# A change to a kernel

A Trainium2 kernel in raw Bass. Each change is traced through the code before it is run; then its result is given, and at the end why.

## The inputs

From the reference program:

~~~python
D_MODEL = 1024
BATCH = 1
SEQ = 512
DEPTH = 1
MIX_A = D_MODEL // 2
MIX_B = D_MODEL - MIX_A
CHUNK = 128
A_GROUPS = 4
A_GROUP_DIM = MIX_A // A_GROUPS
B_HEAD_DIM = 64
B_HEADS = MIX_B // B_HEAD_DIM
LORA_W = 64
LORA_A = 64
LORA_G = 160
RWKV_COLS = 3 * MIX_B + LORA_W + LORA_A + LORA_G
IN_COLS = 2 * MIX_A + RWKV_COLS
FFN_HIDDEN = ((8 * D_MODEL + 3 * 256 - 1) // (3 * 256)) * 256
ALPHA = (2 * DEPTH) ** 0.25
BETA = (8 * DEPTH) ** -0.25
LN_EPS = 1e-5
GN_EPS = 64e-5
D_MIX = D_MODEL
D_NSA = D_MIX // 2
D_CONV = D_MIX - D_NSA
HEAD_DIM = 64
N_HEADS = D_NSA // HEAD_DIM
N_KV = 2
REP = N_HEADS // N_KV
KV_W = N_KV * HEAD_DIM
N_GATES = 3 * N_HEADS
D_IN = D_NSA + 6 * KV_W + N_GATES + 3 * D_CONV
L_CMP = 32
S_CMP = 16
L_SLC = 64
N_SEL = 16
WINDOW = 512
Q_BLOCK = 128
CMP_HIDDEN = 256
CONV_W = 3
D_FF = 2816
N_BUCKETS = 32
MAX_DIST = 128
RMS_EPS = 1e-6
NEG = -1e30
FORCE_BONUS = 1e4
_drawn_inputs = setup_inputs
def setup_inputs(seed=0):
    out = dict(first_inputs(seed))
    for name, value in second_inputs(seed + 1).items():
        if name != "x":
            out[name + "_2"] = value
    return out
def setup_inputs(seed=0):
    import zlib
    import numpy as np
    out = dict(_drawn_inputs(seed))
    spreads = {}
    factors = {'b_ada': 2.867,
     'sg_ln_g': 8.0,
     'sg_ln_b': 38.459,
     'b_s': 4.264,
     'w_up': 7.739,
     'a0': 8.0,
     'k_k': 36.487,
     'k_a': 8.0,
     'lnx_g': 8.0,
     'lnx_b': 40.588,
     'pe_cmp_k_2': 3.769}
    for name, (base, spread) in spreads.items():
        noise = np.random.default_rng([zlib.crc32(name.encode()), seed]).standard_normal(out[name].shape)
        drawn = base * np.exp(spread * noise) if base else spread * noise
        out[name] = jnp.asarray(drawn.astype(out[name].dtype))
    for name, factor in factors.items():
        out[name] = (out[name] * factor).astype(out[name].dtype)
    return out
~~~

## The kernel

This version passes the check below. Parts that the changes do not touch are left out, as marked.

~~~python
import math
import numpy as np
import concourse.bass as bass
from concourse import mybir
F32 = mybir.dt.float32
F32R = mybir.dt.float32r
ACT = mybir.ActivationFunctionType
ALU = mybir.AluOpType
AX_X = mybir.AxisListType.X
P = 128
SEQ = 512
TT = SEQ // P
DM = 1024
KC = DM // P
# ... lines 15 to 20 left out
FFN = 2816
FT = FFN // P
# ... lines 23 to 27 left out
N_CMP = (SEQ - L_CMP) // S_CMP + 1
CMP_HID = 256
CMP_W = 32
# ... lines 31 to 56 left out
    half = (j // 16) == (i // 16)
# ... lines 58 to 69 left out
def weight_units():
# ... lines 71 to 96 left out
    units += [(f"down2_{n}", "w_ffn_down_2", 2 * n * P, 2, ((0, DM),)) for n in range(FT // 2)]
    return units
UNITS = weight_units()
UNIT_AT = {u[0]: n for n, u in enumerate(UNITS)}
UNIT_SIZE = [u[3] * sum(w for _, w in u[4]) for u in UNITS]
UNIT_START = [sum(UNIT_SIZE[:n]) for n in range(len(UNITS) + 1)]
# ... lines 103 to 109 stand in the diff
    def __init__(self, eng, own):
        self.eng, self.own, self.count, self.last = eng, own, {}, None
    def done(self, ins, sem=None):
        sem = self.own if sem is None else sem
# ... lines 114 to 118 left out
    def step(self, ins, sem=None):
        self.done(ins, sem)
        self.settle()
class Banks:
    def __init__(self):
        self.fills = [0] * 8
        self.drains = {"dve": [0] * 8, "act": [0] * 8}
        self.of = {}
        self.turn = 0
        self.shared = range(4, 8)
    def add(self, name, bank=None, dve=0, act=0, unit=None, ada=None):
        if bank is None:
            bank = self.shared[self.turn % len(self.shared)]
            self.turn += 1
        before = {e: self.drains[e][bank] for e in self.drains}
        if unit is None and ada is None:
            self.fills[bank] += 1
        self.drains["dve"][bank] += dve
        self.drains["act"][bank] += act
        after = {e: self.drains[e][bank] for e in self.drains}
        by = "filled" if unit is None and ada is None else "unit_used" if ada is None else "ada_used"
        count = {"filled": self.fills[bank], "unit_used": SPLIT_AT[UNIT_AT[unit]] + 1 if unit else 0, "ada_used": ada}[by]
        self.of[name] = (bank, count, before, after, by)
def plan_banks():
# ... lines 143 to 149 stand in the diff
    def dense_rows(name, last_unit, act=0):
        for t in range(TT):
            for j in range(2):
                b.add((name, t, j), 2 * t + j, dve=1, act=act, unit=last_unit if (t, j) == (TT - 1, 1) else None)
# ... lines 154 to 157 left out
    for name in W_IN1[:8]:
        dense(name, drains=[dict(dve=1, act=1)] * (1 if name == "lora1" else 2))
# ... lines 160 to 163 left out
    for name in ("pv0", "pv1", "pu0", "pu1"):
        dense(name, drains=[dict(act=1)] * 2)
# ... lines 166 to 168 left out
    for kind, *args in CHUNK_SCHEDULE:
        if kind == "stage":
            stage, p = args
            for name, drains in STAGE_BANKS[stage]:
                b.add((name[0], p, *name[1:]), **drains)
# ... lines 174 to 192 left out
        elif kind == "norm" and args[1] == 6:
            b.add(("yt", args[0]), act=1)
    b.shared = range(4, 8)
    def turned_halves(stage, **drains):
# ... lines 197 to 204 stand in the diff
        dense(f"up1_{m}", drains=[dict(act=1), dict(dve=1)])
    dense_rows("ff1", f"down1_{FT // 2 - 1}")
    plan_second(b, dense, dense_rows, turned_halves)
    return b.of
def plan_prep(b, p, part):
    for name, at, drain in (("z", 0, dict(act=1)), ("a", 0, dict(act=1)), ("kk", 6, dict(dve=1)),
                            ("bonus", 13, dict(dve=1)), ("g", 13, dict(act=1))):
# ... lines 212 to 256 left out
def chunk_schedule():
# ... lines 258 to 260 left out
        for n, (stage, q) in enumerate(STAGE_ORDER):
# ... lines 262 to 271 left out
    begun = [("out1", n, t, k) for n in range(2) for k in range(2) for t in range(TT - 1)]
    for n, step in enumerate(chain):
# ... lines 274 to 276 left out
        elif n % 2:
            order += begun[:1]
            begun = begun[1:]
    for part in range(7):
        order += [("norm", 2, part), ("norm", 3, part)]
        if part in (1, 2, 3, 4, 5):
            order += begun[:1]
            begun = begun[1:]
# ... lines 285 to 293 left out
FIRST_UNITS = ("cmp", "slc", "gates", "win", "q0", "q1")
# ... lines 295 to 308 left out
        dense(name, drains=FIRST_DRAINS[name])
# ... lines 310 to 320 left out
        dense(name, drains=[dict(act=1) if name[:2] == "cg" else dict(dve=1)] * 2)
# ... lines 322 to 332 left out
def build(nc, src, out):
# ... lines 334 to 344 left out
    def sem(name):
        return ctx.enter_context(nc.semaphore(name))
    raw = [place(f"raw{i}", [P, 2048])[0] for i in range(RAW)]
# ... lines 348 to 351 left out
    act_hi, _ = place("act_hi", [P, KC, SEQ], F32R)
    act_lo, _ = place("act_lo", [P, KC, SEQ], F32R)
    xres, _ = place("xres", [P, TT, DM])
    acc_at = byte["at"]
    acc, _ = place("acc", [P, 2 * DM])
# ... lines 357 to 364 left out
    mv, _ = place("mean_var", [P, TT, 2])
    rstd, _ = place("rstd", [P, TT])
# ... lines 367 to 445 left out
    gate = here("gate", [P, TT, 24])
# ... lines 447 to 478 left out
               "act": [sem(f"act_drained{i}") for i in range(8)]}
    raw_landed = [sem(f"raw_landed{i}") for i in range(RAW)]
    hi_ready, lo_ready, unit_used, ada_used = sem("hi_ready"), sem("lo_ready"), sem("unit_used"), sem("ada_used")
# ... lines 482 to 488 stand in the diff
                             "y_hi", "y_lo", "y_lo_last", "gates_ready", "var1", "root1", "xn2_ready", "affine2", "hid_hi_ready",
                             "hid_ready", "var2", "root2", "offset_ready", "ss3", "root3", "xn3_ready", "grow_ready", "strip_ready", "blk_ready", "hc_ready", "low_ready",
                             "zeroed", "cmp_scaled", "exp_done", "gate_ready", "o_ready", "upper_free", "y2_hi", "y2_lo", "squares_ready",
# ... lines 492 to 494 left out
    def bank(name):
        return banks[job(name)[0]]
    def claim(pe, name):
        b, _, before, _, _ = job(name)
# ... lines 499 to 506 left out
    def await_drained(eng, name, by):
        b, _, _, after, _ = job(name)
        eng.wait_ge(drained[by][b], after[by])
    def await_part(eng, name, by, n):
        b, _, before, _, _ = job(name)
# ... lines 512 to 514 left out
    def drained_at(name, by):
        b, _, _, after, _ = job(name)
        return drained[by][b], after[by]
    def drain(name, by):
        return drained[by][job(name)[0]]
    def raw_ready(eng, n):
        eng.wait_ge(raw_landed[n % RAW], 16 * (n // RAW + 1))
# ... lines 522 to 525 left out
    def tok(t):
        return slice(t * P, (t + 1) * P)
# ... lines 528 to 538 left out
    row2_a, a2 = place("row2_a", [P, DM], F32, e1 - FT * SEQ * 4)
    row2_b, a2 = place("row2_b", [P, DM], F32, a2)
    def second_act(act, a, convert, affine_half, square_x, root_x, scaled_x):
# ... lines 542 to 546 left out
        def turned(name, values):
# ... lines 548 to 555 left out
        def compress(kv):
# ... lines 557 to 565 left out
            else:
                for n in range(2 * N_KV):
                    rows = slice(CMP_W * n, CMP_W * n + N_CMP)
                    a.done(act.activation(vc4[rows, n, :], b[rows, HD * n:HD * n + HD], ACT.Copy),
                           drain(("compressed", kv), "act"))
        for name in FIRST_UNITS:
# ... lines 572 to 574 left out
            if name in ("cmp", "q0", "q1"):
                for j in range(2):
# ... lines 577 to 580 left out
                    for g in range(N_KV):
                        rows = head_of(g)
# ... lines 583 to 638 left out
        for k in range(PAIRS):
            await_full(act, ("turn_o", k))
            a.done(act.activation(act_hi[:, k, :], bank(("turn_o", k))[:], ACT.Copy), drain(("turn_o", k), "act"))
        act.dma_start(row3[:], src["mix_post"].partition_broadcast(P)).then_inc(load["rows3"], 16)
# ... lines 643 to 653 left out
        for half in range(2):
# ... lines 655 to 668 left out
        for m in range(FT):
            convert()
            name = f"up2_{m}"
            pair = [acc[:, SEQ * (2 * (m % 2) + j):SEQ * (2 * (m % 2) + j) + SEQ] for j in range(2)]
# ... lines 673 to 680 left out
        for n in range(FT // 2):
            if n < FT // 2 - 2:
                convert()
            if n == 0:
                await_full(act, (f"up2_{FT - 1}", 1))
                act.dma_start(row4[:], src["ffn_post"].partition_broadcast(P)).then_inc(load["rows4"], 16)
# ... lines 687 to 693 stand in the diff
            pe_at = COLS["pe_" + kv]
            if j:
                await_full(dve, ("raw_hidden", "k"))
            for g in range(N_KV):
                rows = slice(HD * g, HD * g + HD)
                x = kvc[rows, j, :].rearrange("p (m l o) -> p o l m", l=8, o=2)
# ... lines 700 to 705 left out
        def low_queries(name):
            for j in range(2):
                await_drained(dve, (name, j), "act")
                for g in range(N_KV):
                    h = 2 * int(name[1]) + j + REP * g
                    d.done(V.scalar_tensor_tensor(out=q2[head_of(1 - g), h, :], in0=bank((name, j))[head_of(g), :],
                                                  scalar=-(HD ** -0.5), in1=q2[head_of(g), h, :].bitcast(F32),
                                                  op0=ALU.mult, op1=ALU.subtract), drain((name, j), "dve"))
        def low_keys(name, keys):
            await_drained(dve, (name, 0), "act")
            for g in range(N_KV):
                for half in (g, 1 - g):
                    d.done(V.tensor_tensor(keys[1][head_of(half), g, :], bank((name, 0))[head_of(g), :],
                                           keys[0][head_of(g), g, :].bitcast(F32), ALU.subtract), drain((name, 0), "dve"))
# ... lines 720 to 730 left out
        d.done(V.tensor_tensor(kc2[1][:, :, 0:N_CMP], bank(("compressed", "k"))[:, 0:N_KV * N_CMP].rearrange("p (g n) -> p g n", g=N_KV),
                               kc2[0][:, :, 0:N_CMP].bitcast(F32), ALU.subtract), drain(("compressed", "k"), "dve"))
# ... lines 733 to 737 left out
        def lo_of_convolution(k):
            dve.wait_ge(S["y2_hi"], k + 1)
            tt(act_lo[:, 4 + k, :], bgT[:, k, :], act_hi[:, 4 + k, :].bitcast(F32), ALU.subtract, sem=S["y2_lo"])
# ... lines 741 to 776 left out
        for n, name in enumerate(SLOT_UNITS):
            for slot in slots_of(n):
# ... lines 779 to 796 left out
                if 0 <= slot - 1 < len(ITEMS):
# ... lines 798 to 805 left out
                    ts(weights4[:, item % 4:item % 4 + 1], weights4[:, item % 4:item % 4 + 1],
                       gate[:, i, 3 * h + part:3 * h + part + 1], sem=S["weight_ready"])
            if name[:2] == "xt":
                for j in range(2):
                    k = 2 * int(name[2]) + j
                    await_full(dve, (name, j))
                    tt(cgT[:, k, :], bank((name, j))[:], cgT[:, k, :], ALU.mult, sem=drain((name, j), "dve"))
            elif name[:2] == "bg":
# ... lines 814 to 816 left out
                for j in range(2):
                    k = 2 * int(name[2]) + j
                    await_full(dve, (name, j))
                    tt(bgT[:, k, :], bank((name, j))[:], bgT[:, k, :], ALU.mult, sem=drain((name, j), "dve"))
        for k in (2, 3):
            lo_of_convolution(k)
        for k in range(PAIRS):
            await_full(dve, ("turn_o", k))
            await_drained(dve, ("turn_o", k), "act")
            tt(act_lo[:, k, :], bank(("turn_o", k))[:], act_hi[:, k, :].bitcast(F32), ALU.subtract, sem=drain(("turn_o", k), "dve"))
        def add_rms(stage, e, t, row, between=()):
            dve.wait_ge(S["rms_root"], TT * e + t + 1)
            d.step(V.reciprocal(rstd[:, t:t + 1], rstd[:, t:t + 1]))
            halves = [slice(SEQ * j, SEQ * j + SEQ) for j in range(2)]
# ... lines 831 to 835 left out
            for j, h in enumerate(halves):
                tt(xres[:, t, h], xres[:, t, h], bank((stage, t, j))[:], ALU.add, sem=drain((stage, t, j), "dve"))
        def last_rows(t):
# ... lines 839 to 842 left out
            for j in range(2):
                name, h = ("ff2", t, j), slice(SEQ * j, SEQ * j + SEQ)
                if (t, j) == (TT - 1, 1):
                    stt(bank(name)[:], bank(name)[:], rstd[:, t:t + 1], row4[:, h], ALU.mult, ALU.mult)
                    tt(xres[:, t, h], xres[:, t, h], bank(name)[:], ALU.add, sem=drain(name, "dve"))
# ... lines 848 to 853 stand in the diff
            add_rms("mix2", 0, t, row3)
            add_rms("mix2", 0, u, row3, between=(t,))
            inverse_x(1, u)
            affine_lo_half("h4", half, "nfp")
        for m in range(FT):
            name = f"up2_{m}"
            pair = [acc[:, SEQ * (2 * (m % 2) + j):SEQ * (2 * (m % 2) + j) + SEQ] for j in range(2)]
# ... lines 861 to 868 left out
            tt(pair[1], pair[1], pair[0], ALU.mult, sem=S["prod2"])
            dve.wait_ge(S["hid2_hi"], m + 1)
            tt(hid_lo[:, m, :], pair[1], hid_hi[:, m, :].bitcast(F32), ALU.subtract, sem=S["hid2_lo"])
# ... lines 872 to 874 left out
    def second_pe(pe, three, next_unit, dense_feature, dense_token, dense_rows, dense_halves, fill):
        def compress_first(kv):
# ... lines 877 to 881 left out
            for l in range(L_CMP // 2):
                rows = head_of(l % 2)
                mm = pe.matmul(bank(("raw_hidden", kv))[rows, 0:CMP_HID], blk[:, l, :], w1[:, l, :], start=l < 2, stop=l >= L_CMP // 2 - 2)
            fill(("raw_hidden", kv), mm)
        def compress(kv):
            claim(pe, ("hidden", kv))
            await_drained(pe, ("raw_hidden", kv), "act")
            for half in range(2):
                for j in range(2):
                    kept = ident[:, HD * j:HD * j + HD].rearrange("p (g n) -> p g n", n=CMP_W)[:, :, 0:N_CMP]
                    mm = pe.matmul(bank(("hidden", kv))[:, 2 * N_CMP * half:2 * N_CMP * half + 2 * N_CMP], raw_hidden[:, P * half:P * half + P],
                                   kept, start=j == 0, stop=j == 1)
# ... lines 894 to 980 left out
        for k in range(PAIRS):
            claim(pe, ("turn_o", k))
            await_drained(pe, ("values", len(ITEMS) - 1), "dve")
            for t in range(TT):
                mm = pe.transpose(bank(("turn_o", k))[:, tok(t)], o[:, t, P * k:P * k + P], ident[:])
# ... lines 986 to 992 stand in the diff
        dense_rows("ff2", "down2", FT // 2, (hid_hi, hid_lo),
                   ready={n: (S["hid2_lo"], 2 * n + 2) for n in range(FT // 2)})
    block = ctx.enter_context(nc.Block())
    CHUNK_TILES = ((0, 1), (2, 3))
    def finish(sp):
        for t in range(TT - 1):
            sp.wait_ge(S["added"], 2 * t + 2)
            sp.dma_start(out[0, tok(t), :], xres[:, t, :]).then_inc(load["out"], 16)
        t = TT - 1
        sp.wait_ge(S["added"], 2 * t + 1)
        sp.dma_start(out[0, tok(t), 0:SEQ], xres[:, t, 0:SEQ]).then_inc(load["out"], 16)
        await_drained(sp, ("ff2", t, 1), "dve")
        sp.dma_start(out[0, tok(t), SEQ:DM], xres[:, t, SEQ:DM]).then_inc(load["out"], 16)
        sp.wait_ge(load["out"], 16 * (TT + 1))
# ... lines 1007 to 1013 stand in the diff
                m = n - RAW
                if m in SPLIT_AT:
                    sp.wait_ge(lo_ready, SPLIT_AT[m] + 1)
                else:
                    sp.wait_ge(ada_used, m + 1 - sum(1 for i in SPLIT_UNITS if i < m))
# ... lines 1019 to 1024 stand in the diff
                sp.dma_start(relb[0:N_BUCKETS, :], src["rel_bias_t"]).then_inc(load["rel"], 16)
                sp.dma_start(onehot[0:N_BUCKETS, :], const("onehot")[0:N_BUCKETS]).then_inc(load["rel"], 16)
                sp.dma_start(row_a[:], src["emb_ln_g"].partition_broadcast(P)).then_inc(load["rows0"], 16)
                sp.dma_start(row_b[:], src["emb_ln_b"].partition_broadcast(P)).then_inc(load["rows0"], 16)
            elif UNITS[n][0] == "k1":
                sp.dma_start(wup[:], src["lora_up"]).then_inc(load["masks"], 16)
                sp.dma_start(gup[:], src["g_up_pad"]).then_inc(load["masks"], 16)
                sp.dma_start(masks[:], const("mask_s")).then_inc(load["masks"], 16)
                sp.dma_start(mask_de[:], const("mask_de").rearrange("p (a b) -> p a b", a=2)).then_inc(load["masks"], 16)
                sp.dma_start(ident64[:], const("ident64")).then_inc(load["masks"], 16)
            elif UNITS[n][0] == "r0":
                sp.dma_start(up[:], const("up")).then_inc(load["gmlp"], 16)
                sp.dma_start(wsT[:], src["w_s_t"]).then_inc(load["gmlp"], 16)
                sp.dma_start(bs[:], src["b_s"].partition_broadcast(P)).then_inc(load["gmlp"], 16)
                sp.dma_start(sg_g[:], src["sg_ln_g"].partition_broadcast(P)).then_inc(load["gmlp"], 16)
                sp.dma_start(sg_b[:], src["sg_ln_b"].partition_broadcast(P)).then_inc(load["gmlp"], 16)
                sp.dma_start(bias4[:], src["b_gates"]).then_inc(load["bias"], 16)
# ... lines 1042 to 1046 left out
        def times(out, x, y, sem=None):
# ... lines 1048 to 1075 left out
    def _(pool):
        o = Order(pool, pool_step)
        def split(units):
            for n in units:
# ... lines 1080 to 1085 left out
                pool.tensor_tensor(wlo[i % SPLIT][:, :size], raw[n % RAW][:, :size], whi[i % SPLIT][:, :size],
                                   ALU.subtract).then_inc(lo_ready, 1)
# ... lines 1088 to 1108 left out
        for t in range(TT):
            for j in range(2):
                if (t, j) != (TT - 1, 1):
                    h, at = slice(SEQ * j, SEQ * j + SEQ), DM * (t % 2) + SEQ * j
                    await_drained(pool, ("ff2", t, j), "dve")
                    o.step(pool.tensor_tensor(xres[:, t, h], xres[:, t, h], acc[:, at:at + SEQ], ALU.add), S["added"])
    @block.scalar
    def _(act):
        a = Order(act, act_step)
        at = [0]
        def convert():
# ... lines 1120 to 1126 stand in the diff
                   hi_ready)
        act.wait_ge(load["params"], 16)
        a.done(act.activation(pc[:, COLS["c"]:COLS["c"] + KC], pc[:, COLS["c"]:COLS["c"] + KC], ACT.Silu), S["silu_c"])
        act.wait_ge(S["consts_ready"], 4)
# ... lines 1131 to 1133 left out
        def normalise(n, t, sem):
            act.wait_ge(S["offset_ready"], TT * n + t + 1)
            a.done(act.activation(xres[:, t, :], xres[:, t, :], ACT.Identity, bias=mv[:, t, 0:1], scale=rstd[:, t:t + 1]), sem)
# ... lines 1137 to 1139 left out
        def mod_half(k):
            await_full(act, ("ada0", k))
            a.done(act.activation(acc[:, 256 * (k % 2):256 * (k % 2) + 256], bank(("ada0", k))[:, 0:256], ACT.Copy),
                   drain(("ada0", k), "act"))
        def affine_hi(k):
            await_drained(act, ("cols0", k), "dve")
            await_full(act, ("h1", k))
            a.done(act.activation(act_hi[:, k, :], bank(("h1", k))[:], ACT.Identity, bias=affine[:, 1, k:k + 1],
# ... lines 1148 to 1161 stand in the diff
        affine_hi(1)
        for k in range(2, KC):
            mod_half(k)
            affine_hi(k)
# ... lines 1166 to 1202 left out
        def bias_rows():
            await_full(act, "bias")
            a.step(act.activation(grow[:, 0:SEQ], bank("bias")[0:N_HEADS, :], ACT.Copy, scale=-1.0), drain("bias", "act"))
            act.wait_ge(S["future_ready"], 1)
            act.dma_start(scratch, grow[:].unsqueeze(1).to_broadcast([N_HEADS, P, GRID])).then_inc(load["strip0"], 16)
# ... lines 1208 to 1246 left out
        def chunk_act(stage, p):
# ... lines 1248 to 1250 left out
            def source(name):
# ... lines 1252 to 1262 left out
            elif stage == "tb":
                turned = lambda x: x.rearrange("p (t h n) -> p h t n", h=2, n=HD)
# ... lines 1265 to 1325 left out
        act.dma_start(row_a[:], src["ln1_g"].partition_broadcast(P)).then_inc(load["rows1"], 16)
        act.dma_start(row_b[:], src["ln1_b"].partition_broadcast(P)).then_inc(load["rows1"], 16)
        for n in range(2):
            convert()
        def affine_half(stage, half, part):
            for k in range(KC):
                name = (stage, half, k // 2)
                await_full(act, name)
                to, of = act_hi[:, k, HALF * half:HALF * half + HALF], half_of(bank(name), k)
# ... lines 1335 to 1345 left out
        act.wait_ge(S["affine1"], 1)
        for half in range(2):
# ... lines 1348 to 1356 left out
        def ffn_first(m):
# ... lines 1358 to 1360 left out
            a.done(act.activation(acc[:, 0:SEQ], bank((name, 0))[:], ACT.Silu), drain((name, 0), "act"))
            await_drained(act, (name, 1), "dve")
            a.done(act.activation(hid_hi[:, m, :], acc[:, SEQ:2 * SEQ], ACT.Copy), S["hid_hi_ready"])
        for m in range(FT):
            ffn_first(m)
        for n in range(FT // 2 - 2):
            convert()
            if n == 2:
                act.wait_ge(unit_used, SPLIT_AT[UNIT_AT["down1_2"]] + 1)
# ... lines 1370 to 1376 stand in the diff
                   S["x_rms_root"])
        def scaled_x(e, t):
            act.wait_ge(S["x_inverse"], TT * e + t + 1)
            a.done(act.activation(diag[:, t, :], ident[:], ACT.Copy, scale=x_sums[:, t:t + 1]), S["xn3_ready"])
        for half in range(2):
# ... lines 1382 to 1395 left out
    def _(dve):
        d = Order(dve, dve_step)
        V = dve
        def ts(out, in0, s1, s2=None, op0=ALU.mult, op1=None, sem=None):
            d.step(V.tensor_scalar(out, in0, s1, s2, op0, op1) if op1 is not None else
                   V.tensor_scalar(out, in0, s1, None, op0), sem)
        def tt(out, a, b, op, sem=None):
            d.step(V.tensor_tensor(out, a, b, op), sem)
        def stt(out, a, s, b, op0, op1, sem=None):
            d.step(V.scalar_tensor_tensor(out=out, in0=a, scalar=s, in1=b, op0=op0, op1=op1), sem)
        def low_part(name):
            n = UNIT_AT[name]
            i, size = SPLIT_AT[n], UNIT_SIZE[n]
            if i:
                dve.wait_ge(lo_ready, i)
            dve.wait_ge(hi_ready, i + 1)
            d.step(V.tensor_tensor(wlo[i % SPLIT][:, :size], raw[n % RAW][:, :size], whi[i % SPLIT][:, :size].bitcast(F32),
                                   ALU.subtract), lo_ready)
# ... lines 1414 to 1417 left out
        def offset(t):
            stt(mv[:, t, 0:1], mv[:, t, 0:1], -1.0, rstd[:, t:t + 1], ALU.mult, ALU.mult, sem=S["offset_ready"])
# ... lines 1420 to 1423 left out
        def affine_row(t, g, b, sem=None):
            tt(xres[:, t, :], xres[:, t, :], g[:], ALU.mult)
            tt(xres[:, t, :], xres[:, t, :], b[:], ALU.add, sem)
        def mod_column(k):
# ... lines 1428 to 1431 left out
            stt(affine[:, 1, k:k + 1], b[:, 256:257], sh, affine[:, 1, k:k + 1], ALU.add, ALU.add, sem=drain(("cols0", k), "dve"))
        def affine_lo(k):
# ... lines 1434 to 1437 left out
            tt(act_lo[:, k, :], full, act_hi[:, k, :].bitcast(F32), ALU.subtract, sem=S["h_lo"])
        def mod_columns(sums, part, g, b, sh, sc, sem=None):
            tt(modc[:], sums, pc[:, COLS[sh]:COLS[sh] + 2 * KC], ALU.add, sem=sem)
# ... lines 1441 to 1443 left out
            tt(affine[:, part + 1, :], affine[:, part + 1, :], modc[:, 0:KC], ALU.add, sem=S["affine1"])
# ... lines 1445 to 1454 left out
        ts(omu[:], pc[:, COLS["mu_l"]:COLS["mu_l"] + N_MU], -1.0, 1.0, ALU.mult, ALU.add)
        ts(modc[:, 0:KC], pc[:, COLS["b_sc1"]:COLS["b_sc1"] + KC], 1.0, op0=ALU.add)
        ts(oka[:], pc[:, COLS["k_a"]:COLS["k_a"] + 4], -1.0, 1.0, ALU.mult, ALU.add)
        for t in range(TT):
            dve.wait_ge(load[f"x{t}"], 16)
            layer_stats(t, xres[:, t, :])
# ... lines 1461 to 1472 stand in the diff
                dest[:, 1:SEQ], ALU.mult, ALU.add, sem=drain((name, j), "dve"))
        def prep_dve(p, part):
            a_, cs, sq = operands[p]["ar"][:, 1, :], work["cs"][:], work["sq"][:]
            if part == 1:
# ... lines 1477 to 1480 left out
                tt(a_, cs, a_, ALU.subtract, sem=S["cs_ready"])
            elif part == 6:
                await_full(dve, ("kk", p))
                ts(sq, bank(("kk", p))[:], 1e-24, op0=ALU.max, sem=drain(("kk", p), "dve"))
# ... lines 1485 to 1490 left out
        def pv_stats():
# ... lines 1492 to 1495 left out
            ts(rstd[:], mv[:, :, 1], LN_EPS, op0=ALU.add, sem=S["pv_std"])
        def bonus_dve(p):
            await_full(dve, ("bonus", p))
            tt(rT[:, p, :], bank(("bonus", p))[:], vT[:, p, :], ALU.mult, sem=drain(("bonus", p), "dve"))
        for n, name in enumerate(W_IN1):
# ... lines 1501 to 1504 left out
                    d.step(V.tensor_copy(stats[:, 0, 0:1], stats[:, 0, 0:1]), S["shift_ready"])
# ... lines 1506 to 1513 left out
            if n == KC - 1:
                dve.wait_ge(load["gmlp"], 80)
                tt(wsT[:], wsT[:], up[:].unsqueeze(1).to_broadcast([P, 4, P]), ALU.mult, sem=S["wst_ready"])
# ... lines 1517 to 1536 left out
        def add(name, o, x, y):
            d.done(V.tensor_tensor(o, x, y, ALU.add), drain(name, "dve"))
        def chunk_dve(stage, p):
# ... lines 1540 to 1542 left out
            def source(name):
# ... lines 1544 to 1596 left out
        def norm_dve(p, part):
# ... lines 1598 to 1606 left out
            elif part == 1:
                d.step(V.tensor_reduce(out=y_mean[q][:], in_=y, op=ALU.add, axis=AX_X))
                ts(y_mean[q][:], y_mean[q][:], -1.0 / HD)
                tt(y, y, spread(y_mean[q]), ALU.add, sem=S["y_centred"])
            elif part == 3:
                dve.wait_ge(S["y_sq"], p + 1)
                d.step(V.tensor_reduce(out=y_var[q][:], in_=squares_y[q][:].rearrange("p (b n) -> p b n", n=HD), op=ALU.add, axis=AX_X))
                ts(y_var[q][:], y_var[q][:], 1.0 / HD, GN_EPS, ALU.mult, ALU.add, sem=S["y_var"])
            elif part == 5:
                dve.wait_ge(S["norm_root"], p + 1)
                d.step(V.reciprocal(y_var[q][:], y_var[q][:]))
                tt(y, y, spread(y_var[q]), ALU.mult, sem=S["y_norm"])
            elif part == 7 and p >= 2:
                norm_side(d, p)
        for kind, *args in CHUNK_SCHEDULE:
# ... lines 1622 to 1636 left out
            elif kind == "mixer" and args[0] >= 2:
                n = args[0]
                dve.wait_ge(S["y_hi"], n + 1)
                tt(act_lo[:, 4 + n, :], vT[:, n, :], act_hi[:, 4 + n, :].bitcast(F32), ALU.subtract, sem=S["y_lo_last"])
        def residual(stage, t, gate, keep=False):
# ... lines 1642 to 1648 stand in the diff
                    stt(b, xres[:, t, h], ALPHA, b, ALU.mult, ALU.add)
                else:
                    stt(xres[:, t, h], xres[:, t, h], ALPHA, b, ALU.mult, ALU.add, sem=drain((stage, t, j), "dve"))
                d.step(V.bn_stats(stats[:, j, :], b if keep else xres[:, t, h]))
            d.step(V.bn_aggr(mv[:, t, :], stats[:]), S["var1"])
# ... lines 1654 to 1656 left out
        def inverse_x(e, t):
            dve.wait_ge(S["x_rms_root"], TT * e + t + 1)
            d.step(V.reciprocal(x_sums[:, t:t + 1], x_sums[:, t:t + 1]), S["x_inverse"])
        def affine_lo_half(stage, half, part):
            for k in range(KC):
                name, to = (stage, half, k // 2), slice(HALF * half, HALF * half + HALF)
                await_drained(dve, name, "act")
                of, hi, lo = half_of(bank(name), k), act_hi[:, k, to].bitcast(F32), act_lo[:, k, to]
                if isinstance(part, str):
                    stt(lo, of, col(part, k), hi, ALU.mult, ALU.subtract, sem=drain(name, "dve"))
                    continue
                ts(of, of, affine[:, part, k:k + 1], affine[:, part + 1, k:k + 1], ALU.mult, ALU.add)
                if k % 2:
# ... lines 1670 to 1675 stand in the diff
            if half == 0:
                residual("mix1", t, acc[:, 0:DM])
            residual("mix1", u, acc[:, 0:DM])
            for x in (t, u):
                inverse(1 + x, x)
# ... lines 1681 to 1686 stand in the diff
            await_drained(dve, (name, 0), "act")
            tt(acc[:, SEQ:2 * SEQ], bank((name, 1))[:], acc[:, 0:SEQ], ALU.mult, sem=drain((name, 1), "dve"))
            dve.wait_ge(S["hid_hi_ready"], m + 1)
            tt(hid_lo[:, m, :], acc[:, SEQ:2 * SEQ], hid_hi[:, m, :].bitcast(F32), ALU.subtract, sem=S["hid_ready"])
# ... lines 1691 to 1723 stand in the diff
        def three(o, l, r, first, last):
            pe.matmul(o, l[0], r[0], start=first, stop=False)
            pe.matmul(o, l[0], r[1], start=False, stop=False)
            return pe.matmul(o, l[1], r[0], start=False, stop=last)
# ... lines 1728 to 1765 left out
        def rows_product(stage, n, n_units, weights, parts, t, k, turned=False):
            (hi, lo), (hi_in, lo_in) = weights, parts
            for j in range(2):
                c, f = slice(SEQ * j, SEQ * j + SEQ), 2 * ((n + 2) % 4 if turned else n) + k
                last = n == n_units - 1 and k == 1
                mm = three(bank((stage, t, j))[:], (hi_in[:, f, tok(t)], lo_in[:, f, tok(t)]),
                           (hi[:, k, c], lo[:, k, c]), n == k == 0, last)
# ... lines 1773 to 1779 stand in the diff
                    continue
                weights = next_unit(f"{unit}_{n}")[0]
                order = [(t, k) for k in range(2) for t in range(TT)]
                if n == 0 and stage in ("ff1", "ff2"):
                    order = [(t, k) for tiles in ((2, 3), (0, 1)) for k in range(2) for t in tiles]
                if n == n_units - 1:
                    order = [(t, k) for t in range(TT) for k in range(2)]
                if ready is not None and n in ready:
                    pe.wait_ge(*ready[n])
                for t, k in order:
                    if n == k == 0:
                        for j in range(2):
                            claim(pe, (stage, t, j))
                    mm = rows_product(stage, n, n_units, weights, parts, t, k, turned)
                if n < n_units - 1:
                    mm.then_inc(unit_used, 1)
# ... lines 1796 to 1810 stand in the diff
                claim(pe, (stage, half, i))
            for t in range(2):
                pe.wait_ge(ready[0], ready[1] + 2 * half + t + 1)
                for k in range(KC):
                    at, x = HALF * (k % 2) + P * t, source[:, 2 * half + t, P * k:P * k + P]
                    o = bank((stage, half, k // 2))[:, at:at + P]
                    if stage == "h2":
                        mm = pe.transpose(o, x, ident[:])
                    else:
                        mm = pe.matmul(o, x, diag[:, 2 * half + t, :], start=True, stop=True)
                    if t and k % 2:
                        fill((stage, half, k // 2), mm)
# ... lines 1823 to 1829 stand in the diff
                        weights.append(next_unit(name)[0])
                        for j in range(2):
                            claim(pe, (name, j))
                    hi, lo = weights[u]
                    def product(j, k):
                        c = slice(P * j, P * j + P)
                        mm = three(bank((name, j))[:, to], (hi[:, k, c], lo[:, k, c]), (act_hi[:, k, to], act_lo[:, k, to]),
                                   k == 0, k == KC - 1)
                        if half and k == KC - 1:
# ... lines 1839 to 1844 stand in the diff
                    for k in range(KC):
                        if stage == "h2":
                            await_drained(pe, (stage, half, k // 2), "dve")
# ... lines 1848 to 1883 left out
        def turn_x(features, wait=False):
            for k in features:
                claim(pe, ("h1", k))
            for t in range(TT):
                if wait:
                    pe.wait_ge(S["xn_ready"], t + 1)
# ... lines 1890 to 1912 left out
        lora0 = next_unit("lora0")
        first_products("lora0", lora0, 0)
        for b in range(2, KC):
# ... lines 1916 to 1920 left out
            if b == 4:
                k0 = next_unit("k0")
# ... lines 1923 to 1969 left out
        def chunk_pe(stage, p):
# ... lines 1971 to 1978 left out
            def diagonal(o, l, r, blocks=range(2 * TT)):
                for n, b in enumerate(blocks):
                    for c in range(NCH):
                        x, rows = r(b, chunk_of(c)), chunk_of(c)
# ... lines 1983 to 1985 left out
            def crossed(z, l):
                for t in range(TT):
                    for h in range(2):
                        for c in range(NCH):
                            rows, written = chunk_of(c), chunk_of(c ^ h)
# ... lines 1991 to 2022 left out
            elif stage == "mv":
# ... lines 2024 to 2026 left out
                for t in range(TT):
                    for h in range(2):
                        for c in range(NCH):
                            rows, at = chunk_of(c), P * t + HD * h
                            mm = product(out[0][rows, at:at + HD], s["blk"][rows, h, t, HD + 3 * CH:HD + 4 * CH], s["vt"][rows, t, head_of(h)])
                last = [mm]
            elif stage == "q2":
                for h in range(2):
                    await_drained(pe, ("n", p, h), "dve")
                    for n, b in enumerate(heads[h]):
                        for w, (l, r) in enumerate(((of_blk(HD + CH), low(0)), (low(0), of_blk(HD + CH)))):
                            for c in range(NCH):
                                rows, at = chunk_of(c), 2 * CH * n + CH * w
# ... lines 2040 to 2091 left out
            elif stage == "g2":
                await_drained(pe, ("tk", p), "act")
                for t in range(TT):
                    for h in range(2):
                        for c in range(NCH):
                            rows = chunk_of(c)
# ... lines 2098 to 2101 left out
            elif stage == "yl":
                for t in range(TT):
                    for h in range(2):
                        at = P * t + HD * h
                        for k, r, first in ((HD, lambda rows: s["z0"][rows, t, h, HD:P], True),
                                            (HD + 2 * CH, lambda rows: s["vt"][rows, t, head_of(h)], False)):
                            for c in range(NCH):
                                rows = chunk_of(c)
# ... lines 2110 to 2153 left out
        begun = []
        def out1(n, t, k):
            if len(begun) == n:
                begun.append(next_unit(f"out1_{n}")[0])
                pe.wait_ge(S["y_lo"], 1)
# ... lines 2159 to 2164 left out
        for kind, *args in CHUNK_SCHEDULE:
# ... lines 2166 to 2176 left out
                columns(*args)
            elif kind == "sgu":
                spatial(*args)
            elif kind == "mod_rows":
# ... lines 2181 to 2187 stand in the diff
        dense_rows("ff1", "down1", FT // 2, (hid_hi, hid_lo),
                   ready={n: (S["hid_ready"], 2 * n + 2) for n in range(FT // 2)})
        second_pe(pe, three, next_unit, dense_feature, dense_token, dense_rows, dense_halves, fill)
    ctx.close()
def lay_out(inputs):
# ... lines 2193 to 2210 left out
    parts = []
    for _, matrix, row, tiles, ranges in UNITS:
# ... lines 2213 to 2229 left out
def kernel(**inputs):
# ... lines 2231 to 2234 left out
    src = {n[3:]: nc.dram_tensor(n, a.shape, mybir.dt.from_np(a.dtype), kind="ExternalInput").ap()
# ... lines 2236 to 2239 left out
~~~

## The check

Each version is built for the chip and then run in the instruction-level simulator with its race detector on. The run must end, and the outputs must be finite and agree with the reference within bounds. A version can fail by a data race, a semaphore race, a deadlock, NaN or inf, wrong values, a read of memory that it has not written, or a refusal by the build. The simulator fills memory that was never written with NaN and refuses most reads of bytes that still belong to an earlier tile.

## Change 1, to the kernel above

~~~diff
--- before.py
+++ after.py
@@ -103,7 +103,7 @@
 SPLIT_UNITS = [n for n, u in enumerate(UNITS) if u[1] != "w_ada"]
 SPLIT_AT = {n: i for i, n in enumerate(SPLIT_UNITS)}
 RAW, SPLIT = 3, 2
-BY_VECTOR = [UNIT_AT[name] for name in ("lora0", "k0")]
+BY_VECTOR = [UNIT_AT[name] for name in ("out1_3", f"down1_{FT // 2 - 1}", "out2_3")]
 HALF = SEQ // 2
 W_IN1 = ("lora0", "k0", "lora1", "k1", "r0", "r1", "v0", "v1", "pv0", "pv1", "pu0", "pu1")
 class Order:
@@ -143,7 +143,7 @@
     b = Banks()
     turn = [0]
     def dense(name, drains):
-        pair = 2 * (turn[0] % 2)
+        pair = 4 if name in ("up1_0", FIRST_UNITS[0]) else 2 * (turn[0] % 2)
         turn[0] += 1
         for j, drain in enumerate(drains):
             b.add((name, j), pair + j, unit=name if j == len(drains) - 1 else None, **drain)
@@ -197,8 +197,8 @@
         pair = 2 * (turn[0] % 2)
         for i, bank in enumerate((pair, pair + 1, 2 - pair, 3 - pair)):
             b.add((stage, 0, i), bank, **drains)
-        for i in range(KC // 2):
-            b.add((stage, 1, i), KC // 2 + i, **drains)
+        for i, bank in enumerate((4, 5, 6, 7) if stage == "h4" else (pair, pair + 1, 6, 7)):
+            b.add((stage, 1, i), bank, **drains)
     dense_rows("mix1", "out1_3")
     turned_halves("h2", dve=1, act=2)
     for m in range(FT):
@@ -482,7 +482,7 @@
     act_step, dve_step, pool_step = sem("act_step"), sem("dve_step"), sem("pool_step")
     load = {n: sem(f"load_{n}") for n in ("x0", "x1", "x2", "x3", "params", "consts", "masks", "gmlp", "rows0", "rows1", "rows2",
                                           "bias", "out", "rel", "tabs", "w1", "strip0", "strip", "rows3", "rows4")}
-    S = {n: sem(n) for n in ("consts_ready", "silu_c", "future_ready", "xn_ready", "affine1", "h_hi", "h_lo", "shift_ready", "lora_ready",
+    S = {n: sem(n) for n in ("gated", "row2_ready", "consts_ready", "silu_c", "future_ready", "xn_ready", "affine1", "h_hi", "h_lo", "shift_ready", "lora_ready",
                              "kk_raw", "kk_sq", "cs_ready", "exp_ready", "minus_ready", "r_ready", "ep_ready", "rows_free", "root_ready", "inverse_ready", "norm_root", "prep_ready",
                              "operands_ready", "u_ready", "wst_ready", "pv_ready", "pv_std", "pv_root", "gelu_ready",
                              "r0_ready", "zero_ready", "y_centred", "y_sq", "y_var", "y_norm", "yb_ready",
@@ -687,7 +687,7 @@
                 a.step(act.activation(eps[:, 3:4], eps[:, 2:3], ACT.Sqrt))
         for t in range(TT):
             squares_of_rows("ff2", 1, t, rms_t2)
-    def second_dve(dve, d, ts, tt, stt, affine_lo_half, inverse_x):
+    def second_dve(dve, d, ts, tt, stt, affine_lo_half, inverse_x, low_part):
         V = dve
         def windows(kv):
             j = "kv".index(kv)
@@ -848,6 +848,7 @@
                 else:
                     at = DM * (t % 2) + SEQ * j
                     stt(acc[:, at:at + SEQ], bank(name)[:], rstd[:, t:t + 1], row4[:, h], ALU.mult, ALU.mult, sem=drain(name, "dve"))
+        low_part("out2_3")
         dve.wait_ge(load["rows3"], 16)
         for half in range(2):
             t, u = 2 * half, 2 * half + 1
@@ -986,7 +987,8 @@
             fill(("turn_o", k), mm)
         dense_rows("mix2", "out2", 4, (act_hi, act_lo),
                    ready={0: (S["y2_lo"], 2), 1: (S["y2_lo"], 4), 2: drained_at(("turn_o", 1), "dve"),
-                          3: drained_at(("turn_o", 3), "dve")}, turned=True)
+                          3: drained_at(("turn_o", 3), "dve")}, turned=True,
+                   turn=("h4", xres, (S["xn3_ready"], TT)))
         dense_halves(("up2_0", "up2_1"), "h4", xres, (S["xn3_ready"], TT))
         for m in range(2, FT):
             dense_feature(f"up2_{m}", 2)
@@ -1007,7 +1009,7 @@
     @block.sync
     def _(sp):
         sp.dma_start(pc[:], src["params"]).then_inc(load["params"], 16)
-        for t in range(TT):
+        for t in range(2):
             sp.dma_start(xres[:, t, :], src["x"][0, tok(t), :]).then_inc(load[f"x{t}"], 16)
         for n in range(len(UNITS)):
             if n >= RAW:
@@ -1019,6 +1021,8 @@
             sp.dma_start(raw[n % RAW][:, :UNIT_SIZE[n]],
                          src["weights"][:, UNIT_START[n]:UNIT_START[n + 1]]).then_inc(raw_landed[n % RAW], 16)
             if n == 0:
+                for t in range(2, TT):
+                    sp.dma_start(xres[:, t, :], src["x"][0, tok(t), :]).then_inc(load[f"x{t}"], 16)
                 sp.dma_start(ident[:], const("ident")).then_inc(load["consts"], 16)
                 sp.dma_start(bd64[:], const("bd64")).then_inc(load["consts"], 16)
             elif UNITS[n][0] == "ada0_7":
@@ -1120,7 +1124,10 @@
             i = at[0]
             at[0] += 1
             n = SPLIT_UNITS[i]
-            raw_ready(act, n)
+            if UNITS[n][0][:6] == "down1_":
+                act.wait_ge(S["gated"], int(UNITS[n][0][6:]) + 1)
+            else:
+                raw_ready(act, n)
             if i >= SPLIT:
                 act.wait_ge(unit_used, i - SPLIT + 1)
             a.done(act.activation(whi[i % SPLIT][:, :UNIT_SIZE[n]], raw[n % RAW][:, :UNIT_SIZE[n]], ACT.Copy),
@@ -1148,14 +1155,14 @@
                                   scale=affine[:, 0, k:k + 1]), drain(("h1", k), "act"))
         root_of_variance(0, 0)
         root_of_variance(1, 1)
+        convert()
         normalise(0, 0, S["xn_ready"])
         root_of_variance(2, 2)
         normalise(0, 1, S["xn_ready"])
         root_of_variance(3, 3)
         normalise(0, 2, S["xn_ready"])
-        convert()
+        mod_half(0)
         normalise(0, 3, S["xn_ready"])
-        mod_half(0)
         mod_half(1)
         affine_hi(0)
         convert()
@@ -1370,7 +1377,10 @@
                 act.dma_start(row2_a[:], src["ln2_g"].partition_broadcast(P)).then_inc(load["rows2"], 16)
                 act.dma_start(row2_b[:], src["ln2_b"].partition_broadcast(P)).then_inc(load["rows2"], 16)
         def square_x(e, t):
-            await_drained(act, (("ff1", "mix2")[e], t, 1), "dve")
+            if (e, t) == (0, 2):
+                act.wait_ge(S["row2_ready"], 2)
+            else:
+                await_drained(act, (("ff1", "mix2")[e], t, 1), "dve")
             a.step(act.activation(xn2[:, t, :], xres[:, t, :], ACT.Square, accum_out=x_sums[:, t:t + 1]))
         def root_x(e, t):
             a.done(act.activation(x_sums[:, t:t + 1], x_sums[:, t:t + 1], ACT.Sqrt, bias=eps[:, 1:2], scale=1.0 / DM),
@@ -1461,12 +1471,9 @@
             if t:
                 scale_and_offset(t - 1)
         scale_and_offset(TT - 1)
-        low_part("lora0")
         for k in range(KC):
             mod_column(k)
             affine_lo(k)
-            if k == 1:
-                low_part("k0")
         def shifted(name, j, dest, mu, sem=None):
             await_drained(dve, (name, j), "act")
             stt(dest[:, 1:SEQ], bank((name, j))[:, 0:SEQ - 1], pc[:, COLS["mu_l"] + mu:COLS["mu_l"] + mu + 1],
@@ -1642,7 +1649,8 @@
             halves = [slice(SEQ * j, SEQ * j + SEQ) for j in range(2)]
             for j, h in enumerate(halves):
                 await_full(dve, (stage, t, j))
-                tt(bank((stage, t, j))[:], bank((stage, t, j))[:], gate[:, h], ALU.mult)
+                if gate is not None:
+                    tt(bank((stage, t, j))[:], bank((stage, t, j))[:], gate[:, h], ALU.mult)
             for j, h in enumerate(halves):
                 b = bank((stage, t, j))[:]
                 if keep:
@@ -1670,6 +1678,7 @@
                     pair = slice(k - 1, k + 1)
                     tt(act_lo[:, pair, to], bank(name)[:].rearrange("p (k n) -> p k n", k=2), act_hi[:, pair, to].bitcast(F32),
                        ALU.subtract, sem=drain(name, "dve"))
+        low_part("out1_3")
         await_drained(dve, ("mod_rows", 3), "act")
         for half in range(2):
             t, u = 2 * half, 2 * half + 1
@@ -1681,6 +1690,11 @@
             if half == 0:
                 residual("mix1", 2, acc[:, 0:DM])
             affine_lo_half("h2", half, 2)
+        def gated_unit(n):
+            unit = UNIT_AT[f"down1_{n}"]
+            raw_ready(dve, unit)
+            rows = raw[unit % RAW][:].rearrange("p (k n) -> p k n", k=2)
+            tt(rows, rows, acc[:, DM:2 * DM].unsqueeze(1).to_broadcast([P, 2, DM]), ALU.mult, sem=S["gated"])
         for m in range(FT):
             name = f"up1_{m}"
             await_full(dve, (name, 1))
@@ -1691,33 +1705,38 @@
             if m < TT:
                 dve.wait_ge(load["rows1"], 32)
                 affine_row(m, row_a, row_b)
+            if FT - 3 <= m < FT - 1:
+                gated_unit(m - FT + 3)
+        for n in range(2, FT // 2):
+            gated_unit(n)
         dve.wait_ge(load["rows2"], 32)
-        gate = acc[:, DM:2 * DM]
         def second_norm(t, between=()):
             inverse(1 + TT + t, t)
             halves = [slice(SEQ * j, SEQ * j + SEQ) for j in range(2)]
+            kept = t != 2
+            of = [bank(("ff1", t, j))[:] if kept else xres[:, t, h] for j, h in enumerate(halves)]
             for j, h in enumerate(halves):
-                b = bank(("ff1", t, j))[:]
-                stt(b, b, mv[:, t, 0:1], row2_a[:, h], ALU.subtract, ALU.mult)
+                stt(of[j], of[j], mv[:, t, 0:1], row2_a[:, h], ALU.subtract, ALU.mult)
             for x in between:
                 inverse_x(0, x)
             for j, h in enumerate(halves):
-                stt(xres[:, t, h], bank(("ff1", t, j))[:], rstd[:, t:t + 1], row2_b[:, h], ALU.mult, ALU.add,
-                    sem=drain(("ff1", t, j), "dve"))
-        residual("ff1", 0, gate, keep=True)
+                stt(xres[:, t, h], of[j], rstd[:, t:t + 1], row2_b[:, h], ALU.mult, ALU.add,
+                    sem=drain(("ff1", t, j), "dve") if kept else S["row2_ready"])
+        low_part(f"down1_{FT // 2 - 1}")
+        residual("ff1", 0, None, keep=True)
         for half in range(2):
             t, u = 2 * half, 2 * half + 1
             if half == 0:
-                residual("ff1", u, gate, keep=True)
+                residual("ff1", u, None, keep=True)
             second_norm(t)
             if half:
-                residual("ff1", u, gate, keep=True)
+                residual("ff1", u, None, keep=True)
             second_norm(u, between=(t,))
             inverse_x(0, u)
             if half == 0:
-                residual("ff1", 2, gate, keep=True)
+                residual("ff1", 2, None)
             affine_lo_half("h3", half, "nmp")
-        second_dve(dve, d, ts, tt, stt, affine_lo_half, inverse_x)
+        second_dve(dve, d, ts, tt, stt, affine_lo_half, inverse_x, low_part)
     @block.tensor
     def _(pe):
         used = [0]
@@ -1773,7 +1792,7 @@
                 if last:
                     mm.then_inc(full_sem((stage, t, j))[0], 1)
             return mm
-        def dense_rows(stage, unit, n_units, parts, begun=None, ready=None, turned=False):
+        def dense_rows(stage, unit, n_units, parts, begun=None, ready=None, turned=False, turn=None):
             halves = stage != "ff2"
             for n in range(n_units - 2 if halves else n_units):
                 if begun is not None and n < len(begun):
@@ -1796,15 +1815,18 @@
             if not halves:
                 return
             last_two = {}
-            for n, tiles in ((n_units - 2, (0, 1, 2)), (n_units - 1, (0, 1)), (n_units - 2, (3,)), (n_units - 1, (2, 3))):
+            middle = (2, 3)
+            for n, tiles in ((n_units - 2, (0, 1)), (n_units - 1, (0, 1)), (n_units - 2, middle), (n_units - 1, (2, 3))):
                 if n not in last_two:
                     last_two[n] = next_unit(f"{unit}_{n}")[0]
                     if ready is not None and n in ready:
                         pe.wait_ge(*ready[n])
                 for t in tiles:
+                    if turn is not None and (n, t) == (n_units - 1, TT - 1):
+                        turn_half(turn[0], 0, *turn[1:])
                     for k in range(2):
                         mm = rows_product(stage, n, n_units, last_two[n], parts, t, k, turned)
-                if tiles == (3,):
+                if tiles == middle and n == n_units - 2:
                     mm.then_inc(unit_used, 1)
         def turn_half(stage, half, source, ready):
             for i in range(KC // 2):
@@ -1823,7 +1845,8 @@
         def dense_halves(names, stage, source, ready):
             weights = []
             for half in range(2):
-                turn_half(stage, half, source, ready)
+                if (half, stage) not in ((0, "h2"), (1, "h2"), (0, "h4")):
+                    turn_half(stage, half, source, ready)
                 to = slice(HALF * half, HALF * half + HALF)
                 for u, name in enumerate(names):
                     if half == 0:
@@ -1839,6 +1862,8 @@
                             mm.then_inc(full_sem((name, j))[0], 1)
                     if u:
                         for j in range(2):
+                            if (j, half, stage) == (1, 0, "h2"):
+                                turn_half(stage, 1, source, ready)
                             for k in range(KC):
                                 product(j, k)
                         continue
@@ -2181,7 +2206,7 @@
                 mod_rows(*args)
             elif kind == "out1":
                 out1(*args)
-        dense_rows("mix1", "out1", 4, (act_hi, act_lo), begun, {2: (S["y_lo"], 2), 3: (S["y_lo_last"], 2)})
+        dense_rows("mix1", "out1", 4, (act_hi, act_lo), begun, {2: (S["y_lo"], 2), 3: (S["y_lo_last"], 2)}, turn=("h2", xres, (S["xn_ready"], TT)))
         dense_halves(("up1_0", "up1_1"), "h2", xres, (S["xn_ready"], TT))
         for m in range(2, FT):
             dense_feature(f"up1_{m}", 2)
~~~

### Trace

1. The hunks, in diff order.
 - `BY_VECTOR`: the low halves done by DVE become out1_3, down1_10 and out2_3; lora0 and k0 leave it. This touches wlo and lo_ready.
 - `dense`: up1_0 and cmp move to banks 4,5.
 - `turned_halves`: half 1 of every stage but h4 takes pair, pair+1, 6, 7.
 - Semaphores `gated` and `row2_ready` are added.
 - `second_dve` takes `low_part` and calls it for out2_3.
 - mix2 and mix1 pass `turn=`.
 - The x2 and x3 loads move behind raw unit 0.
 - `convert` waits on `gated` for down1 units.
 - At the start of ACT, `convert` and `mod_half(0)` move up.
 - `square_x(0,2)` waits on `row2_ready`.
 - The DVE calls for lora0 and k0 go.
 - `residual` accepts gate None.
 - `gated_unit` multiplies raw by acc[:, DM:2DM]. `second_norm(2)` works in xres.
 - `dense_rows` reorders the last two units and turns half 0 early. `dense_halves` moves turns for h2.

2. Gate algebra. The old code multiplied hid@W by the gate per output column. The new code scales the columns of W: `rows = raw...rearrange("p (k n) -> p k n", k=2)`. A down1 unit is 2 tiles of width 1024, so its size is 2048 and it fills raw exactly. PE indexes `hi[:, k, c]`, the same layout. The gate was already one [P, DM] tile used for all four token tiles with BATCH 1, so each partition holds the same row. Values agree up to rounding.

3. Who writes raw, and when? DVE waits `raw_landed` and multiplies in place. ACT waits `gated >= n+1` and writes whi. `low_part` orders its raw read by hi_ready, which follows gated. The next DMA into the slot waits lo_ready. That chain orders DVE's write before the refill. acc[:, DM:2DM] is clear of the FFN scratch, which uses acc[:, 0:1024].

4. Could `gated` deadlock? The printed line `if n == 2: act.wait_ge(unit_used, SPLIT_AT[UNIT_AT["down1_2"]] + 1)` fits convert n=2 being down1_4 (slot wait i-1), so the nine converts are down1_2..10. The 22 `ffn_first` steps then cover up1_2..21, down1_0 and down1_1. ACT at m=20 waits gated 1, given by DVE at the end of m=19, which needs only ACT's m=19. ACT at m=21 waits gated 2, from m=20. Raw slots: down1_0 reuses the slot of up1_19, whose low part is done before output m=19 exists. A middle trip, gated_unit(5), needs lo of down1_2, hence up1_22-equivalent down1_0 used by PE. The last, gated_unit(10), needs lo of down1_7, hence down1_5 used. PE's loop over n=0..8 waits for each unit's lo_ready, for hid_ready and for claims already drained. No cycle.

5. `low_part("down1_10")` waits lo_ready i (through down1_9) and hi_ready i+1. ACT's convert needs down1_8 used, given at the end of PE's loop. wlo slot freedom follows from the same unit_used. out1_3 needs out1_1 used, and out2_3 needs out2_1 used; the first increment comes from `out1`, the second from the main loop. DVE holds nothing PE needs before them. Pool must leave these units alone and wait for DVE's lo_ready increment before its own next one; those lines are left out.

6. Last two units of mix1. The order is now out1_2 on tiles 0,1; out1_3 on 0,1; out1_2 on 2,3 with one unit_used; then out1_3 on tile 2, the turn of h2 half 0, and tile 3. Each (n,t) occurs once, and the increment guard fires only for n_units-2. The accumulation start remains at n=k=0.

7. Does the early turn wait on tile 3? It claims banks 0..3, drained by residuals 0 and 1, and waits xn_ready 5 and 6. Those tiles are full already. DVE then does residual 2, whose tile also precedes the turn. ACT must normalise 0 and 1 before waiting out1_3 used. The two converts ahead of `affine_half` are out1_2 and out1_3 if the schedule converted only out1_0 and out1_1. The half loop itself is left out.

8. Does `affine_half` overwrite operands of tile 3? It writes act_hi columns 0..255 for half 0; act_lo likewise. PE tile 3 reads columns 384..511. Tiles 0..2 finished earlier, as the Trainium skill's TensorE page says matmuls complete in program order. Half 1 is turned only after tile 3. Disjoint or ordered. The open group of tile 3 is in banks 6,7, not the turn's 0..3, so no first-matmul flag clears its bits.

9. Banks around h2. up1_0 at 4,5 follows mix1 tile 2, drained before DVE starts low half 0. up1_1 at the other pair follows h2 half 0 i=2,3. Half 1 claims pair, pair+1 (after half 0 i=0,1) and 6,7 (after mix1 tile 3, the first DVE item of half 1). It is turned inside up1_1, j=1, half 0; the group of j=0 is complete. xn_ready 7 and 8 depend on DVE and ACT work that needs no later matmul. up1_2 on pair follows half 1 i=0,1. Plan order per bank equals PE order, so the counts hold.

10. h3. cmp at 4,5 requires ff1 tile 2 drained. `residual("ff1", 2, None)` with keep false drains both banks once into xres, matching dve=1. `second_norm(2)` then gives row2_ready twice, and `square_x(0,2)` waits 2. No double drain. Half 1 on 6,7 follows `second_norm(3)`, which drains tile 3. The skip tuple excludes h3, so its turns stay in place.

11. h4. The turn before tile 3 waits xn3_ready 5 and 6. DVE's half 0 handles mix2 tiles 0 and 1 only. ACT's order of squares is left out; the printed DVE side needs nothing of tile 3. Half 1 keeps banks 4..7, after mix2 tiles 2,3.

12. Start. `convert` earlier waits raw for lora0. The old code already had it before normalise(0,3), and a complete `turn_x` needs all four tiles, so lora0's raw cannot hang on that. `mod_half(0)` before normalise(0,3) needs PE to do ada0_0 before waiting for xn_ready 4; PE's opening lines are left out. x2 and x3 keep their own semaphores, and SP meets no wait before them.

13. Weighing. Every printed dependency closes. The riskiest new access is the half 0 write of act_hi beside PE's tile 3 reads, closed by disjoint columns in `tok(3)`. What remains is possible hangs in unprinted orderings at the start and around the early turns; none is shown. The forecast is a pass.

Verdict before the run: it passes the check (chance of passing: 77 in 100).

### Result

The version passed the check.

## Why change 1 passed

A near version deadlocked:

~~~text
DeadlockException: Deadlock detected!
simulate(): machine quiescent with 16 timeline(s) still parked — deadlock:
  Core 0: ACT waits for DVE, DVE waits for ACT.
  Core 0: ACT is stuck at I-1394 (EventSemaphore, just before kernel.py:1133): gated (Sem154) is 0 and mus
~~~

From that version to this one:

~~~diff
--- before.py
+++ after.py
@@ -1706,6 +1706,6 @@
                 dve.wait_ge(load["rows1"], 32)
                 affine_row(m, row_a, row_b)
-            if m >= FT - 2:
-                gated_unit(m - FT + 2)
+            if FT - 3 <= m < FT - 1:
+                gated_unit(m - FT + 3)
         for n in range(2, FT // 2):
             gated_unit(n)
~~~

The easiest place to break was the handshake on `gated`. `convert` now holds ACT at a down1 unit with `act.wait_ge(S["gated"], int(UNITS[n][0][6:]) + 1)`, so down1_0 needs 1 and down1_1 needs 2. The converts run two units ahead of the FFN step: with FT = 22, steps 20 and 21 of `ffn_first` most likely carry down1_0 and down1_1. The body of `convert` is printed, its call inside `ffn_first` is not.

DVE cannot finish step m without ACT's step m, because it waits `await_drained(dve, (name, 0), "act")` and `hid_hi_ready` at m + 1. Each product must therefore come ahead of those waits, as it does at the end of the previous step. `if FT - 3 <= m < FT - 1` does that: unit 0 at the end of m = 19, unit 1 at the end of m = 20. Units 2 to 10 follow the loop.

The near version used `m >= FT - 2`, which puts unit 0 at the end of m = 20. ACT stands before its step 20 output waiting for the product, and DVE stands in step 20 waiting for that output. The message names exactly the pair ACT and DVE and reads `gated` as 0; that the stuck step is 20 is likely, since the message gives no m. The rule is from the code: a wait must not need work that lies behind it.

On a chip. No chip run of this version is shown, and a pass in the simulator leaves that open.

The trace in hindsight. The forecast was right, and step 4 decided it: "ACT at m=20 waits gated 1, given by DVE at the end of m=19" is the very order the near version breaks. The counts hold: 20 up1 units plus two down1 units fill 22 steps, nine converts cover down1_2 to down1_10, and with RAW = 3 down1_0 takes the slot of up1_19. The pass settles, in the simulator only, the doubts left in step 5 (Pool's skipping of DVE's units), step 7 (converts before h2), step 11 (order of squares) and step 12 (PE's opening), which rested on left-out lines. Steps 2 and 4 also leaned on unprinted lines, for the down1 unit layout and for the convert inside `ffn_first`. Step 13 ranked the act_hi write above this handshake, which was the narrower margin.

To carry over. When one engine's look-ahead convert is made to wait for another engine's product, find the loop step in which the wait stands and check that the product is issued at the end of an earlier step, or at least ahead of any wait of the producing engine for output that lies behind the waiting engine's wait.
